# HGRN level products and predicated score copies narrowed to the useful key rows, and extra PE filler transposes in the MoE routing phase

A Trainium2 kernel in raw Bass, reviewed for correctness before it was run.

## The reference

~~~python
import jax, jax.numpy as jnp
from jax import lax
import numpy as np
D_MODEL = 1024
BATCH = 1
SEQ = 256
DEPTH = 2
D_PLE = 256
HEAD_DIM = 64
FOX_WIDTH = D_MODEL // 2
FOX_HEADS = FOX_WIDTH // HEAD_DIM
HGRN_WIDTH = D_MODEL // 2
HGRN_HEADS = HGRN_WIDTH // HEAD_DIM
HGRN_KEY_DIM = HEAD_DIM
HGRN_VAL_DIM = HEAD_DIM
D_MIX = FOX_WIDTH + HGRN_WIDTH
IN_SPLIT_SIZES = (FOX_WIDTH, FOX_WIDTH, FOX_WIDTH, FOX_HEADS, HGRN_WIDTH, HGRN_WIDTH, HGRN_WIDTH, HGRN_WIDTH)
D_IN = sum(IN_SPLIT_SIZES)
IN_SPLIT_IDX = tuple(int(v) for v in np.cumsum(IN_SPLIT_SIZES)[:-1])
Q_BLOCK = 128
CHUNK = 64
D_FF = 2816
N_EXPERTS = 8
TOP_K = 2
D_EXPERT = 3584
N_DENSE = (DEPTH + 1) // 2
N_MOE = DEPTH // 2
EPS = 1e-6
kernel_name = "hybrid_fox_hgrn2_moe_ple_trunk"
def rmsnorm(x, gain):
    xf = x.astype(jnp.float32)
    y = xf * lax.rsqrt(jnp.mean(xf * xf, axis=-1, keepdims=True) + EPS)
    return (y * gain.astype(jnp.float32)).astype(x.dtype)
def head_rmsnorm(x, gain, n_heads):
    b, s, w = x.shape
    xh = x.reshape(b, s, n_heads, w // n_heads)
    return rmsnorm(xh, gain.reshape(n_heads, w // n_heads)).reshape(b, s, w)
def forgetting_attention(q, k, v, fgate_logit, fgate_bias):
    b, s, _ = q.shape
    h, dh = FOX_HEADS, HEAD_DIM
    q = q.reshape(b, s, h, dh)
    k = k.reshape(b, s, h, dh)
    v = v.reshape(b, s, h, dh)
    log_f = jax.nn.log_sigmoid(fgate_logit.astype(jnp.float32) + fgate_bias.astype(jnp.float32))
    c = jnp.cumsum(log_f, axis=1).transpose(0, 2, 1)
    nb = s // Q_BLOCK
    q_blocks = q.reshape(b, nb, Q_BLOCK, h, dh).transpose(1, 0, 3, 2, 4)
    c_blocks = c.reshape(b, h, nb, Q_BLOCK).transpose(2, 0, 1, 3)
    starts = jnp.arange(nb, dtype=jnp.int32) * Q_BLOCK
    k_pos = jnp.arange(s, dtype=jnp.int32)
    scale = dh ** -0.5
    def attend_block(args):
        q_blk, c_blk, start = args
        logits = jnp.einsum('bhqd,bkhd->bhqk', q_blk, k, preferred_element_type=jnp.float32) * scale
        logits = logits + c_blk[..., None] - c[:, :, None, :]
        q_pos = start + jnp.arange(Q_BLOCK, dtype=jnp.int32)
        causal = k_pos[None, :] <= q_pos[:, None]
        probs = jax.nn.softmax(jnp.where(causal, logits, -jnp.inf), axis=-1)
        return jnp.einsum('bhqk,bkhd->bqhd', probs.astype(v.dtype), v)
    out = lax.map(attend_block, (q_blocks, c_blocks, starts))
    return out.transpose(1, 0, 2, 3, 4).reshape(b, s, h * dh)
def hgrn2_recurrence(q, f_logit, i_in, lower_bound):
    b, s, _ = q.shape
    h, dk, dv = HGRN_HEADS, HGRN_KEY_DIM, HGRN_VAL_DIM
    f32 = jnp.float32
    lb = lower_bound.astype(f32).reshape(h, dk)
    log_f = jnp.logaddexp(jnp.log(lb), jnp.log1p(-lb) + jax.nn.log_sigmoid(f_logit.astype(f32).reshape(b, s, h, dk)))
    key = -jnp.expm1(log_f)
    nc = s // CHUNK
    def to_chunks(a, d):
        return a.reshape(b, nc, CHUNK, h, d).transpose(1, 0, 3, 2, 4)
    q_c = to_chunks(q.astype(f32), dk)
    k_c = to_chunks(key, dk)
    v_c = to_chunks(i_in.astype(f32), dv)
    b_c = jnp.cumsum(to_chunks(log_f, dk), axis=3)
    causal = jnp.tril(jnp.ones((CHUNK, CHUNK), dtype=bool))[:, :, None]
    def chunk_step(state, inp):
        q_t, k_t, v_t, b_t = inp
        decay = jnp.exp(jnp.where(causal, b_t[:, :, :, None, :] - b_t[:, :, None, :, :], -jnp.inf))
        scores = jnp.einsum('bhtd,bhsd,bhtsd->bhts', q_t, k_t, decay)
        out = jnp.einsum('bhts,bhsv->bhtv', scores, v_t) + jnp.einsum('bhtd,bhdv->bhtv', q_t * jnp.exp(b_t), state)
        b_end = b_t[:, :, -1:, :]
        new_state = jnp.exp(b_end[:, :, 0, :])[..., None] * state + jnp.einsum('bhsd,bhsv->bhdv', k_t * jnp.exp(b_end - b_t), v_t)
        return new_state, out
    state0 = jnp.zeros((b, h, dk, dv), f32)
    _, o = lax.scan(chunk_step, state0, (q_c, k_c, v_c, b_c))
    return o.transpose(1, 0, 3, 2, 4).reshape(b, s, h * dv).astype(q.dtype)
def swiglu(u, w_gate, w_up, w_down):
    return (jax.nn.silu(u @ w_gate) * (u @ w_up)) @ w_down
def moe_swiglu(u, w_router, w_gate, w_up, w_down):
    b, s, d = u.shape
    t = u.reshape(b * s, d)
    logits = jnp.dot(t, w_router, preferred_element_type=jnp.float32)
    top_logit, top_idx = lax.top_k(logits, TOP_K)
    top_w = jax.nn.softmax(top_logit, axis=-1)
    gate = jnp.einsum('tk,tke->te', top_w, jax.nn.one_hot(top_idx, N_EXPERTS, dtype=jnp.float32)).astype(u.dtype)
    out = jnp.zeros_like(t)
    for e in range(N_EXPERTS):
        out = out + gate[:, e:e + 1] * swiglu(t, w_gate[e], w_up[e], w_down[e])
    return out.reshape(b, s, d)
def setup_inputs(seed: int = 0) -> dict:
    key = jax.random.key(seed)
    ks = jax.random.split(key, 21)
    def nrm(k, shape, scale):
        return jax.random.normal(k, shape, jnp.float32) * scale
    def gain(k, shape):
        return 1.0 + nrm(k, shape, 0.02)
    return {
        'x': nrm(ks[0], (BATCH, SEQ, D_MODEL), 1.0),
        'p': nrm(ks[1], (DEPTH, BATCH, SEQ, D_PLE), 1.0),
        'w_in': nrm(ks[2], (DEPTH, D_MODEL, D_IN), D_MODEL ** -0.5),
        'fox_gate_bias': 2.0 + nrm(ks[3], (DEPTH, FOX_HEADS), 0.5),
        'fox_out_gain': gain(ks[4], (DEPTH, FOX_WIDTH)),
        'hgrn_lb_logits': nrm(ks[5], (DEPTH, HGRN_WIDTH), 0.1),
        'hgrn_out_gain': gain(ks[6], (DEPTH, HGRN_WIDTH)),
        'w_out': nrm(ks[7], (DEPTH, D_MIX, D_MODEL), D_MIX ** -0.5),
        'mix_norm_gain': gain(ks[8], (DEPTH, D_MODEL)),
        'ffn_norm_gain': gain(ks[9], (DEPTH, D_MODEL)),
        'ple_norm_gain': gain(ks[10], (DEPTH, D_MODEL)),
        'w_ffn_gate': nrm(ks[11], (N_DENSE, D_MODEL, D_FF), D_MODEL ** -0.5),
        'w_ffn_up': nrm(ks[12], (N_DENSE, D_MODEL, D_FF), D_MODEL ** -0.5),
        'w_ffn_down': nrm(ks[13], (N_DENSE, D_FF, D_MODEL), D_FF ** -0.5),
        'w_router': nrm(ks[14], (N_MOE, D_MODEL, N_EXPERTS), D_MODEL ** -0.5),
        'w_exp_gate': nrm(ks[15], (N_MOE, N_EXPERTS, D_MODEL, D_EXPERT), D_MODEL ** -0.5),
        'w_exp_up': nrm(ks[16], (N_MOE, N_EXPERTS, D_MODEL, D_EXPERT), D_MODEL ** -0.5),
        'w_exp_down': nrm(ks[17], (N_MOE, N_EXPERTS, D_EXPERT, D_MODEL), D_EXPERT ** -0.5),
        'w_ple': nrm(ks[18], (DEPTH, D_PLE, D_MODEL), D_PLE ** -0.5),
        'w_ple_gate': nrm(ks[19], (DEPTH, D_MODEL, D_MODEL), D_MODEL ** -0.5),
        'final_norm_gain': gain(ks[20], (D_MODEL,)),
    }
def reference(x, p, w_in, fox_gate_bias, fox_out_gain, hgrn_lb_logits, hgrn_out_gain, w_out, mix_norm_gain, ffn_norm_gain, ple_norm_gain, w_ffn_gate, w_ffn_up, w_ffn_down, w_router, w_exp_gate, w_exp_up, w_exp_down, w_ple, w_ple_gate, final_norm_gain):
    lb_cum = jnp.cumsum(jax.nn.softmax(hgrn_lb_logits.astype(jnp.float32), axis=0), axis=0)
    lower_bounds = lb_cum - lb_cum[0:1]
    h = x
    for i in range(DEPTH):
        u = rmsnorm(h, mix_norm_gain[i])
        z = u @ w_in[i]
        fq, fk, fv, fg, hq, hf, hi, hg = jnp.split(z, IN_SPLIT_IDX, axis=-1)
        a_out = head_rmsnorm(forgetting_attention(fq, fk, fv, fg, fox_gate_bias[i]), fox_out_gain[i], FOX_HEADS)
        r_out = head_rmsnorm(hgrn2_recurrence(hq, hf, hi, lower_bounds[i]), hgrn_out_gain[i], HGRN_HEADS) * jax.nn.silu(hg)
        h = h + jnp.concatenate([a_out, r_out], axis=-1) @ w_out[i]
        u = rmsnorm(h, ffn_norm_gain[i])
        j = i // 2
        if i % 2 == 0:
            h = h + swiglu(u, w_ffn_gate[j], w_ffn_up[j], w_ffn_down[j])
        else:
            h = h + moe_swiglu(u, w_router[j], w_exp_gate[j], w_exp_up[j], w_exp_down[j])
        u = rmsnorm(h, ple_norm_gain[i])
        h = h + (p[i] @ w_ple[i]) * jax.nn.sigmoid(u @ w_ple_gate[i])
    return rmsnorm(h, final_norm_gain)
_drawn_inputs = setup_inputs
def setup_inputs(seed=0):
    import zlib
    import numpy as np
    out = dict(_drawn_inputs(seed))
    spreads = {}
    factors = {'hgrn_out_gain': 4.846,
     'ple_norm_gain': 40.115,
     'final_norm_gain': 25.621,
     'ffn_norm_gain': 2.877,
     'fox_out_gain': 2.723}
    for name, (base, spread) in spreads.items():
        noise = np.random.default_rng([zlib.crc32(name.encode()), seed]).standard_normal(out[name].shape)
        drawn = base * np.exp(spread * noise) if base else spread * noise
        out[name] = __import__('jax').numpy.asarray(drawn.astype(out[name].dtype))
    for name, factor in factors.items():
        out[name] = (out[name] * factor).astype(out[name].dtype)
    return out
~~~

## The kernel before

This version passed the check below.

Parts that the change does not touch are left out, as marked.

~~~python
from contextlib import ExitStack
import concourse.bass as bass
from concourse import mybir
P = 128
DEPTH = 2
SEQ = 256
TT = SEQ // P
D = 1024
KT = D // P
DPLE = 256
PKT = DPLE // P
HD = 64
NH = 8
W = NH * HD
NP = NH // 2
DIN = 7 * W + NH
DFF = 2816
NE = 8
DEX = 3584
NC = 512
HALF = KT // 2
CHUNK = HALF * NC
RAW = 7
SPLIT = 6
LEAD = 4
FFR = (DFF + NC - 1) // NC
EXR = DEX // NC
OVER = (2 * SEQ) // (P + 1)
FIELDS = 7
ITEMS = NE + OVER
EPS = 1e-6
NEG = -1.0e30
LEVELS = [1, 2, 4, 8, 16, 32, 64]
NL = len(LEVELS) + 1
STEPS = len(LEVELS) + 3
ALU = mybir.AluOpType
ACT = mybir.ActivationFunctionType
F32 = mybir.dt.float32
F32R = mybir.dt.float32r
I32 = mybir.dt.int32
U32 = mybir.dt.uint32
AX = mybir.AxisListType.X
COL = dict(fq=0, fk=W, fv=2 * W, fg=3 * W, hq=3 * W + NH, hf=4 * W + NH, hi=5 * W + NH, hg=6 * W + NH)
IN_ORDER = ["hg", "hf", "hq", "fq", "fk", "hi", "fv"]
OUT_ORDER = [(1, 1), (0, 1), (0, 0), (1, 0)]
IN_TRANSPOSED = ["hf", "fq", "fk", "hq"]
ROW_NORM = lambda k: (k % 3) * DEPTH * KT + (k // 3) * KT
GAINS = DEPTH * KT
ROW_FOX = 3 * DEPTH * KT
ROW_HGRN = ROW_FOX + DEPTH * NP
ROW_LB = ROW_HGRN + DEPTH * NP
EXP_ORDER = [("g", 0, 0), ("g", 0, 1), ("u", 0, 0), ("u", 0, 1)]
# ... lines 53 to 56 left out
EXP_LOADS = len(EXP_ORDER)
assert EXP_LOADS % RAW == 0 and EXP_LOADS % SPLIT == 0
def ff_halves(r):
    return 2 if DFF - r * NC >= NC else 1
def static_chunks():
    order = []
    for l in range(DEPTH):
        order += [("in", l, c, hf) for c in IN_ORDER for hf in range(2)]
        order += [("out", l, n, hf) for n, hf in OUT_ORDER]
        if l == 0:
            for r in range(FFR - 1):
                order += [("fg", l, r, hf) for hf in range(2)]
                if r >= 1:
                    order += [("fd", l, r - 1, hf) for hf in range(2)]
                order += [("fu", l, r, hf) for hf in range(2)]
            order += [("fg", l, FFR - 1, 0), ("fu", l, FFR - 1, 0)]
            order += [("fd", l, FFR - 2, hf) for hf in range(2)] + [("fd", l, FFR - 1, 0)]
            order += ple_chunks(l)
    return order
def ple_chunks(l):
    return [("pe", l, 0, 0)] + [("pg", l, n, hf) for n in range(2) for hf in range(2)]
assert ff_halves(FFR - 1) == 1 and all(ff_halves(r) == 2 for r in range(FFR - 1))
QUARTERS = [(0, 0), (0, 1), (1, 0), (1, 1)]
STATIC = static_chunks()
NSTATIC = len(STATIC)
TAIL = ple_chunks(1)
TURN_NORM = [0, 2, 3, 4, 6, 7]
TURN_MIX = [1, 5]
MOE_NORM = 4
def split_before(turn):
    return 4 * turn - (4 if turn > TURN_NORM[MOE_NORM] else 0)
def step_bank(s):
    return 6 if s % 2 == 1 else 4
def decayed_to(s):
    return 1 + 2 * (s - 2)
def done(key):
    return STATIC.index(key) + 1
def trunk(nc, x, p, w_in, fox_gate_bias, fox_out_gain, hgrn_lb_logits, hgrn_out_gain, w_out,
          mix_norm_gain, ffn_norm_gain, ple_norm_gain, w_ffn_gate, w_ffn_up, w_ffn_down, w_router,
          w_exp_gate, w_exp_up, w_exp_down, w_ple, w_ple_gate, final_norm_gain, out):
    ctx = ExitStack()
    with ctx:
        def sb(name, shape, dt=F32):
            return ctx.enter_context(nc.sbuf_tensor(name, shape, dt))
        def sem(name):
            return ctx.enter_context(nc.semaphore(name))
        def sems(name, n):
            return [sem(f"{name}{i}") for i in range(n)]
        raw_at = (nc.sbuf_base + 31) // 32 * 32
        raw = sb("raw", [P, RAW, CHUNK])
        wlo = nc.alloc_sbuf_tensor_at("wlo", [P, RAW, CHUNK], F32R, offset=raw_at)
        whi = sb("whi", [P, SPLIT, CHUNK], F32R)
        h = sb("h", [P, TT, D])
        un = sb("un", [P, TT, D])
        uTh = sb("uTh", [P, KT, SEQ], F32R)
        uTl = sb("uTl", [P, KT, SEQ], F32R)
        hTr_at = (nc.sbuf_base + 31) // 32 * 32
        hTr = sb("hTr", [P, 2, TT * NC], F32R)
        attT = nc.alloc_sbuf_tensor_at("attT", [P, 4, 4, P], F32, offset=hTr_at)
        work_at = (nc.sbuf_base + 31) // 32 * 32
        work = sb("work", [P, 12 * 1024])
        scores = sb("scores", [P, TT, NH, P])
        vec = sb("vec", [P, P])
        rows = sb("rows", [P, P])
        ident = sb("ident", [P, P])
        masks = sb("masks", [P, NL, P])
        causal = sb("causal", [P, P])
        before = sb("before", [P, P])
# ... lines 125 to 158 left out
        cross = region(10240, NH, P)
        keyT = region(7168, NP, SEQ)
        spans, span_at = {}, 8192
        for m in LEVELS[1:]:
            spans[m] = region(span_at, NP * SEQ // m)
            span_at += NP * SEQ // m
# ... lines 165 to 197 left out
        psum = [ctx.enter_context(nc.psum_tensor(f"bank{i}", [P, NC], F32)) for i in range(8)]
# ... lines 199 to 203 left out
        tok = nc.dram_tensor("tok", [SEQ, D], F32).ap()
        ybuf = nc.dram_tensor("ybuf", [2 * SEQ + P, D], F32).ap()
# ... lines 206 to 257 left out
        NN = 3 * DEPTH + 1
# ... lines 259 to 380 left out
        def _(pool):
# ... lines 382 to 394 left out
            nc.gpsimd.memset(ones[:, :], 1.0).then_inc(zeroed, 1)
            nc.gpsimd.memset(scores[:, :, :, :], 0.0).then_inc(zeroed, 1)
            nc.gpsimd.iota(iota[:, :], pattern=[[1, P]], base=0, channel_multiplier=0,
                           allow_small_or_imprecise_dtypes=True).then_inc(consts, 1)
            for t in range(TT):
                nc.gpsimd.iota(row_of[:, t:t + 1], pattern=[[0, 1]], base=2 + 2 * P * t, channel_multiplier=2,
                               allow_small_or_imprecise_dtypes=True).then_inc(rows_known, 1)
            nc.gpsimd.iota(spare, pattern=[[0, 1]], base=2 + 2 * SEQ, channel_multiplier=1,
                           allow_small_or_imprecise_dtypes=True).then_inc(rows_known, 1)
            pool.wait_ge(zeroed, ZEROED)
            nc.gpsimd.affine_select(out=causal[:, :], in_=causal[:, :], compare_op=ALU.is_ge, fill=NEG,
# ... lines 406 to 411 left out
            nc.gpsimd.affine_select(out=pick[:, :, :], in_=pick[:, :, :], compare_op=ALU.not_equal, fill=1.0,
                                    base=-HD, pattern=[[-1, NH], [0, P]], channel_multiplier=1).then_inc(consts, 1)
            nc.gpsimd.affine_select(out=masks[:, NL - 1, :], in_=masks[:, NL - 1, :], compare_op=ALU.not_equal,
                                    fill=1.0, base=0, pattern=[[-1, P]], channel_multiplier=1).then_inc(consts, 1)
            built = 6
            for i, m in enumerate(LEVELS):
                nb = P // (2 * m)
                v = masks[:, i, :].rearrange("p (b u m) -> p b u m", u=2, m=m)[:, :, 1, :]
                nc.gpsimd.affine_select(out=v, in_=v, compare_op=ALU.is_ge, fill=1.0, base=-m,
                                        pattern=[[-2 * m, nb], [0, m]], channel_multiplier=1).then_inc(consts, 1)
                built += 1
                pool.wait_ge(consts, built)
                nc.gpsimd.affine_select(out=v, in_=v, compare_op=ALU.is_ge, fill=0.0, base=0,
                                        pattern=[[-2 * m, nb], [0, m]], channel_multiplier=1).then_inc(consts, 1)
                built += 1
            assert built == CONSTS
# ... lines 428 to 456 left out
        def _(act):
# ... lines 458 to 506 left out
            def head_square(l, j, b, ready, count):
                act.wait_ge(ready, count)
                nc.scalar.activation(sq[:, j % 2, :], bank(b), ACT.Square, scale=HD ** -0.5).then_inc(hsq[l], 1)
            def head_root(l, j):
                c = slice(j * NH, (j + 1) * NH)
# ... lines 512 to 520 left out
            def mixer(l):
                first = STATIC.index(("in", l, "hg", 0))
                def out_of(to, b, func, scale, ready, count):
                    act.wait_ge(ready, count)
                    nc.scalar.activation(to, b, func, scale=scale).then_inc(proj_a[l], 1)
                nc.scalar.preload_act_table(ACT.Silu)
                hi_upto(first + 3)
# ... lines 528 to 531 left out
                for c in range(2):
                    b = bank((3 + c) % 4, 2, SEQ)
                    act.wait_ge(consumed, first + 3 + c)
                    nc.scalar.activation(fT[:, 2 * c:2 * c + 2, :], b, ACT.Sigmoid)
                    nc.scalar.activation(keyT[:, 2 * c:2 * c + 2, :], b, ACT.Sigmoid, scale=-1.0).then_inc(proj_a[l], 1)
                    hi_upto(first + 5 + c)
                nc.scalar.preload_act_table_set("natural_log_exp_and_others")
# ... lines 539 to 556 left out
                for par in range(2):
                    act.wait_ge(lev[l], 2 * (STEPS - 1) + par + 1)
                    nc.scalar.activation(cross[:, par::2, :], bank(step_bank(STEPS - 1) + par, NP, P), ACT.Copy).then_inc(cross_ready[l], 1)
                hi_upto(first + 16)
                out_of(hv[:, 0, :], bank(3), ACT.Copy, 1.0, tile0_in[l], 2)
# ... lines 562 to 584 left out
                if l == 1:
                    act.dma_start(gainrow, ffn_norm_gain[1].rearrange("(a d) -> a d", a=1).to_broadcast([P, D])).then_inc(gainrow_in, 16)
                head_root(l, 2)
                if l == 0:
# ... lines 589 to 715 left out
            nc.scalar.preload_act_table(ACT.Exp)
            act.dma_start(gainrow, ple_norm_gain[1].rearrange("(a d) -> a d", a=1).to_broadcast([P, D])).then_inc(gainrow_in, 16)
            act.dma_start(fgain, final_norm_gain.rearrange("(a d) -> a d", a=1).to_broadcast([P, D])).then_inc(fgain_in, 16)
            act.wait_ge(rdiff, 1)
            nc.scalar.activation(gexp, gdiff, ACT.Exp).then_inc(rexp, 1)
# ... lines 721 to 723 left out
            for q in range(2):
                nc.scalar.activation(ysb[:, q * NC:(q + 1) * NC], ident[:, :].unsqueeze(1).to_broadcast([P, 4, P]), ACT.Copy).then_inc(y_ready, 1)
            act.wait_ge(count_ready, 2)
            n_items = act.value_load(item_expert[0:1, ITEMS:ITEMS + 1], min_val=NE, max_val=ITEMS)
# ... lines 728 to 783 left out
        def _(dve):
            V = nc.vector
# ... lines 786 to 869 left out
            def choose(t):
                c = slice(t * NE, (t + 1) * NE)
                dve.wait_ge(rlog, t + 1)
                link(V.tensor_copy(logit[:, c], bank(t)[:, 0:NE]))
# ... lines 874 to 878 left out
                link(V.tensor_scalar(oh2[:, c], iota[:, 0:NE], topf[:, t * NE + 1:t * NE + 2], None, ALU.is_equal))
            def add_to_h(t, n, of, ready):
                hv_ = h[:, t, n * NC:(n + 1) * NC]
                V.tensor_tensor(hv_, of, hv_, ALU.add).then_inc(ready, 1)
            def halves(v, m):
                f = v.rearrange("p a b -> p (a b)").rearrange("p (b u m) -> p b u m", u=2, m=m)
# ... lines 885 to 892 left out
            def mixer(l):
# ... lines 894 to 896 left out
                if l == 1:
# ... lines 898 to 900 left out
                    for m in range(NP):
                        V.tensor_scalar(keyT[:, m, :], keyT[:, m, :], oml[:, l, m:m + 1], None, ALU.mult).then_inc(
                            key_ready if m == NP - 1 else dchain, 1)
                        chain[0] += 0 if m == NP - 1 else 1
# ... lines 905 to 915 left out
                lo_upto(first + 6)
                for m in LEVELS[:-1]:
                    pair = spans[m].rearrange("p (b u) -> p b u", u=2)
                    link(V.tensor_tensor(spans[2 * m], pair[:, :, 0], pair[:, :, 1], ALU.mult))
# ... lines 920 to 923 left out
                def unit_max(u):
                    t, par, heads = UNITS[u]
                    dve.wait_ge(logits[l], u + 1)
                    n = NC // len(heads)
                    s3 = bank(SBANK[u], len(heads), n)
                    cm = causal[:, :].unsqueeze(1).to_broadcast([P, len(heads), P])
                    link(V.tensor_tensor(s3[:, :, n - P:n], s3[:, :, n - P:n], cm, ALU.add))
                    c0 = t * NH + heads[0]
                    V.tensor_reduce(nmax[:, c0:c0 + 2 * len(heads) - 1:2], s3, AX, ALU.max, negate=True).then_inc(nmax_ready[l], 1)
                def decay(i):
                    m = LEVELS[i]
                    dve.wait_ge(lev[l], 2 * (i + 3))
                    pair = spans[m].rearrange("p (b u) -> p b u", u=2)
                    nb = NP * SEQ // (2 * m)
                    later, earlier = (pair[:, :, k].unsqueeze(2).to_broadcast([P, nb, m]) for k in (1, 0))
                    (_, kl), (qu, _) = halves(keyT, m), halves(qP, m)
                    V.tensor_tensor(kl, kl, later, ALU.mult).then_inc(x_ready[l], 1)
                    V.tensor_tensor(qu, qu, earlier, ALU.mult).then_inc(x_ready[l], 1)
                def take(s):
                    b = step_bank(s)
                    if s >= 1:
                        dve.wait_ge(lev_d[l], 2 * s)
                    for par in range(2):
                        dve.wait_ge(lev[l], 2 * s + par + 1)
                        if s < 2:
                            mask = masks[:, NL - 1, :].bitcast(U32).unsqueeze(1).to_broadcast([P, NP, P])
                            V.copy_predicated(scores[:, s, par::2, :], mask, bank(b + par, NP, P)).then_inc(lev_d[l], 1)
                        else:
                            m = LEVELS[s - 2]
                            nb = P // (2 * m)
                            mask = masks[:, s - 2, :].rearrange("p (b u m) -> p b u m", u=2, m=m)[:, :, 1, :].bitcast(U32)
                            mask = mask.unsqueeze(1).to_broadcast([P, TT * NP, nb, m])
                            to = scores.rearrange("p t h n -> p (t h) n")[:, par::2, :].rearrange("p a (b u m) -> p a b u m", u=2, m=m)[:, :, :, 1, :]
                            of = bank(b + par)[:, 0:TT * NP * HD].rearrange("p (a b m) -> p a b m", a=TT * NP, m=m)
                            V.copy_predicated(to, mask, of).then_inc(lev_d[l], 1)
                def mean_square(j):
                    c = slice(j * NH, (j + 1) * NH)
                    dve.wait_ge(hsq[l], j + 1)
                    link(V.tensor_reduce(hm[:, c], sq[:, j % 2, :].rearrange("p (h d) -> p h d", d=HD), AX, ALU.add))
                    if j >= 2:
                        r = rsum[:, (j - 2) * NH:(j - 1) * NH]
                        dve.wait_ge(probs_ready[l], NH * (j - 1))
                        link(V.scalar_tensor_tensor(ht[:, c], r, EPS, r, ALU.mult, ALU.mult))
                        V.tensor_tensor(hm[:, c], hm[:, c], ht[:, c], ALU.add).then_inc(hms[l], 1)
                    else:
                        V.tensor_scalar(hm[:, c], hm[:, c], EPS, None, ALU.add).then_inc(hms[l], 1)
                def head_norm(j):
                    half, t = 1 - j // 2, j % 2
                    c = slice(j * NH, (j + 1) * NH)
                    dve.wait_ge(hms[l], j + 1)
                    dve.wait_ge(hry[l], j + 1)
                    refine(hm[:, c], hy[:, c], ht[:, c])
                    v = un[:, t, half * W:(half + 1) * W]
                    vt = v.rearrange("p (h d) -> p h d", h=NH)
                    y = hy[:, c].unsqueeze(2).to_broadcast([P, NH, HD])
                    if half == 0:
                        V.tensor_tensor(vt, bank(FOX_BANK[t], NH, HD), y, ALU.mult).then_inc(mix_ready[l], 1)
                    else:
                        link(V.tensor_tensor(vt, bank(HGRN_BANK[t], NH, HD), y, ALU.mult))
                        V.tensor_tensor(v, v, hgate[:, t, :], ALU.mult).then_inc(mix_ready[l], 1)
                def head_part(j):
                    half, t = 1 - j // 2, j % 2
                    return slice(None), slice(4 * half, 4 * half + 4), slice(t * P, (t + 1) * P)
                def head_gained(j):
                    half, t = 1 - j // 2, j % 2
                    row = (ROW_FOX if half == 0 else ROW_HGRN) + l * NP
                    dve.wait_ge(uT_psum, 4 * TURN_MIX[l] + j + 1)
                    g = vec[:, row:row + 4].unsqueeze(2).to_broadcast([P, 4, P])
                    V.tensor_tensor(uT[head_part(j)], bank((FOX_BANK if half == 0 else HGRN_BANK)[t], 4, P), g, ALU.mult).then_inc(tmp_ready, 1)
                def head_rest(j):
# ... lines 994 to 1061 left out
            def add_ple(l, t, n):
                dve.wait_ge(ple_sig[l], 2 * t + n + 1)
                s = slice(n * NC, (n + 1) * NC)
                link(V.tensor_tensor(prod[:, t, s], bank(2 * t + n), sig[:, t, s], ALU.mult))
                V.tensor_tensor(h[:, t, s], h[:, t, s], prod[:, t, s], ALU.add).then_inc(h_ready[3 * l + 3], 1)
# ... lines 1067 to 1242 left out
            def select(i):
                V.tensor_scalar(iitem.unsqueeze(2), items[:, 0:6, bass.ds(i, 1)], 1.0, None, ALU.mult).then_inc(mchain, 1)
                dve.wait_ge(mchain, i * 8)
                choose_slots()
# ... lines 1247 to 1325 left out
            for j, (c0, n) in enumerate(LAST_PARTS):
                dve.wait_ge(ple_sig[1], 4 + j)
                s = slice(c0, c0 + n)
                link(V.tensor_tensor(prod[:, 1, s], bank(3)[:, c0 - NC:c0 - NC + n], sig[:, 1, s], ALU.mult))
                V.tensor_tensor(h[:, 1, s], h[:, 1, s], prod[:, 1, s], ALU.add).then_inc(h_ready[6], 1)
# ... lines 1331 to 1347 left out
        def _(pe):
            T = nc.tensor
# ... lines 1350 to 1352 left out
            def raw(t):
                pe.wait_ge(h_ready[4], 2 * t + 2)
                transposes(t, h)
            def transposes(t, of=un):
                for q in range(2):
                    for c in range(4):
                        last = T.transpose(bank(4 + 2 * t + q, 4, P)[:, c, :], of[:, t, (4 * q + c) * P:(4 * q + c + 1) * P], ident[:, :])
                    last.then_inc(uT_psum, 1)
            def product(o, sth, stl, mvh, mvl, start, stop):
# ... lines 1362 to 1370 left out
            def one_tile(o, w, t, hf, nk):
                wh, wl = w
                s = slice(t * P, (t + 1) * P)
                for k in range(nk):
                    kk = hf * HALF + k
# ... lines 1376 to 1381 left out
            def mixer(l):
# ... lines 1383 to 1393 left out
                def transposed(name, c, between=None):
                    o = bank(begin(), 2, SEQ)
                    wh, wl = arrived(("in", l, name, c))
                    for m in range(2):
                        s = slice(m * P, (m + 1) * P)
                        for k in range(KT):
                            last = product(o[:, m, :], wh[:, k, s], wl[:, k, s], uTh[:, k, :], uTl[:, k, :],
# ... lines 1401 to 1403 left out
                    last.then_inc(consumed, 1)
                def quarter(name, b, t, hf):
                    last = one_tile(bank(b), arrived(("in", l, name, hf)), t, hf, HALF)
                    if t == TT - 1:
                        last.then_inc(consumed, 1)
                    elif hf == 1:
                        last.then_inc(tile0_in[l], 1)
                def forget(c0, n):
                    pe.wait_ge(wfg_in[l], 32)
                    for k in range(KT):
                        last = T.matmul(bank(2)[:, c0:c0 + n], wfg[:, k, :], uT[:, k, c0:c0 + n], start=k == 0, stop=k == KT - 1)
                    if c0 + n == SEQ:
                        last.then_inc(fgp, 1)
                def step(s):
                    b0 = step_bank(s)
                    if s == 0:
                        pe.wait_ge(proj_a[l], 6)
                        if l == 1:
                            pe.wait_ge(key_ready, 1)
                    elif s >= 2:
                        pe.wait_ge(x_ready[l], decayed_to(s))
                        pe.wait_ge(lev_d[l], 2 * (s - 1))
                    if 2 <= s < STEPS - 1:
                        m = LEVELS[s - 2]
                        for t in range(TT):
                            for hp in range(NP):
                                for par in range(2):
                                    b = bank(b0 + par, TT * NP, HD)
                                    r = slice(par * HD, (par + 1) * HD)
                                    later = qP[r, hp, t * P:(t + 1) * P].rearrange("p (b u m) -> p b u m", u=2, m=m)[:, :, 1, :]
                                    last = T.matmul(b[:, t * NP + hp, :], keyT[r, hp, t * P:(t + 1) * P], later, start=True, stop=True)
                                    if t == TT - 1 and hp == NP - 1:
                                        last.then_inc(lev[l], 1)
                        return
                    right, ts_, tt_ = (hqT, s, s) if s < 2 else (qP, 0, 1)
                    for hp in range(NP):
                        for par in range(2):
                            b = bank(b0 + par, NP, P)
                            r = slice(par * HD, (par + 1) * HD)
                            last = T.matmul(b[:, hp, :], keyT[r, hp, ts_ * P:(ts_ + 1) * P],
                                            right[r, hp, tt_ * P:(tt_ + 1) * P], start=True, stop=True)
                            if hp == NP - 1:
                                last.then_inc(lev[l], 1)
                def pair_logits(i):
                    if i == 0:
                        pe.wait_ge(consts, CONSTS)
                        pe.wait_ge(negc_ready[l], 1)
                        pe.wait_ge(proj_a[l], 10)
                        pe.wait_ge(lev_d[l], 2 * (STEPS - 1))
                    if i == 1:
                        pe.wait_ge(cross_ready[l], 2)
                        pe.wait_ge(negl_ready, l + 1)
                    if i == 2:
                        pe.wait_ge(pT_ready[l], 2)
                    u0 = 2 * i
                    t, _, some = UNITS[u0]
                    n = NC // len(some)
                    for j in range(len(some)):
                        both = []
                        for u in (u0, u0 + 1):
                            both.append((bank(SBANK[u])[:, j * n:(j + 1) * n], slice(UNITS[u][1] * HD, (UNITS[u][1] + 1) * HD), UNITS[u][2][j]))
                        for o, r, hd in both:
                            T.matmul(o, qT[r, hd // 2, t * P:(t + 1) * P], kT[r, hd // 2, 0:n], start=True, stop=False)
                        for o, r, hd in both:
                            if t == 0:
                                last = T.matmul(o, pickr[r, hd, :].bitcast(F32), negc[r, 0:n], start=False, stop=True)
                            else:
                                T.matmul(o, pickr[r, hd, :], negr[r, 0, 0:n], start=False, stop=False)
                                last = T.matmul(o, pickr[r, hd, :], negr[r, 1, 0:n], start=False, stop=True)
                            if j == len(some) - 1:
                                last.then_inc(logits[l], 1)
# ... lines 1475 to 1480 left out
                def attend(t):
# ... lines 1482 to 1484 left out
                    for u in ((0, 1) if t == 0 else (2, 3, 4, 5)):
                        for i, hd in enumerate(UNITS[u][2]):
                            for kt in range(nk):
                                last = T.matmul(bank(FOX_BANK[t])[:, hd * HD:(hd + 1) * HD], probsT[u][:, i * nk + kt, :],
                                                fv[:, kt, hd * HD:(hd + 1) * HD], start=kt == 0, stop=kt == nk - 1)
                    last.then_inc(fox_o[l], 1)
                def recur(t):
# ... lines 1492 to 1495 left out
                    for hd in range(NH):
                        o = bank(HGRN_BANK[t])[:, hd * HD:(hd + 1) * HD]
                        if t == 1:
                            T.matmul(o, cross[:, hd, :], hv[:, 0, hd * HD:(hd + 1) * HD], start=True, stop=False)
                        last = T.matmul(o, scores[:, t, hd, :], hv[:, t, hd * HD:(hd + 1) * HD], start=t == 0, stop=True)
                    last.then_inc(hgrn_o[l], 1)
                def head_turn(j):
# ... lines 1503 to 1509 left out
                def out_part(n, hf, t):
                    pe.wait_ge(uT_ready, split_before(TURN_MIX[l]) + 2 * (1 - hf) + t + 1)
                    wh, wl = arrived(("out", l, n, hf))
                    s = slice(t * P, (t + 1) * P)
                    for k in range(HALF):
                        kk = hf * HALF + k
# ... lines 1516 to 1521 left out
                def first_tiles(b):
# ... lines 1523 to 1529 left out
                    pe.wait_ge(hi_a, 1)
                    some(0, 0, uTh, wh0, start=True)
                    norm(0, 1)
                    pe.wait_ge(uT_ready, 1)
# ... lines 1534 to 1548 left out
                    pe.wait_ge(lo_ready, 2)
                    some(0, 1, uTh, wl1, stop=True).then_inc(tile0_in[l], 1)
                    some(1, 1, uTh, wl1)
                    pe.wait_ge(uT_ready, 3)
                    some(1, 0, uTl, wh0).then_inc(consumed, 1)
                    pe.wait_ge(uT_ready, 4)
                    some(1, 1, uTl, wh1, stop=True).then_inc(consumed, 1)
                turn = TURN_NORM[3 * l]
                if l == 1:
# ... lines 1558 to 1667 left out
            def turn_hidden(r):
                for t in range(TT):
# ... lines 1670 to 1672 left out
                    last.then_inc(ffT_ps, 1)
            def down_part(w, t, cc, c, of, start, stop):
                wh, wl = w
                for n in range(2):
                    s = slice(n * NC, (n + 1) * NC)
                    last = product(bank(4 + 2 * t + n), of[0][:, t, cc, :], of[1][:, t, cc, :], wh[:, c, s], wl[:, c, s],
                                   start=start, stop=stop)
                return last
# ... lines 1681 to 1705 left out
            L = FFR - 1
# ... lines 1707 to 1734 left out
            pe.wait_ge(pT_rd[0], 1)
            for t in range(TT):
                embed(0, arrived(PLE0[0]), t)
            gated(0, lambda k: arrived(PLE0[k]), lambda: norm(3, 0))
            mixer(1)
            def warm(n):
                for _ in range(n):
                    T.transpose(bank(2)[:, 0:P], ident[:, :], ident[:, :])
            pe.wait_ge(small_in, 48)
            def scores_of(t):
                for k in range(KT):
                    if t == 1 and k == 0:
                        pe.wait_ge(turned_q0, 1)
                    elif t == 0 and k == 0:
                        pe.wait_ge(tmp_ready, 4 * TURN_NORM[MOE_NORM] + 2)
                    elif t == 1 and k == HALF:
                        pe.wait_ge(tmp_ready, 4 * TURN_NORM[MOE_NORM] + 3)
                    last = T.matmul(bank(t)[:, 0:NE], uT[:, k, t * P:(t + 1) * P], wr[:, k, :], start=k == 0, stop=k == KT - 1)
                last.then_inc(rlog, 1)
            scores_of(0)
            raw(1)
            warm(4)
            scores_of(1)
            one = ones[:, 0:P]
            s0, s1 = selected[:, 0:NE], selected[:, NE:2 * NE]
            pe.wait_ge(sel_count, 1)
            T.matmul(bank(RANKS)[:, 0:NE], before[:, :], s0, start=True, stop=True)
            T.matmul(bank(RANKS)[:, NE:2 * NE], one, s0, start=True, stop=False)
            T.matmul(bank(COUNTS)[:, 0:NE], one, s0, start=True, stop=False)
            turn_p(1)
            pe.wait_ge(sel_count, 2)
            T.matmul(bank(RANKS)[:, NE:2 * NE], before[:, :], s1, start=False, stop=True).then_inc(ranks, 1)
            T.matmul(bank(COUNTS)[:, 0:NE], one, s1, start=False, stop=True).then_inc(ranks, 1)
            def rows_of_item(i, b, s):
                pe.wait_ge(sel_ready, i * 2 + 2)
                for t in range(TT):
                    last = T.matmul(bank(b)[:, 0:2], s[:, t, :], iitem[:, 2 + t:5 + t:2], start=t == 0, stop=t == TT - 1)
                last.then_inc(row_ps, 1)
            def turn_tokens(i):
                pe.wait_ge(xg_in, i * 16)
                for q in range(2):
                    for c in range(4):
                        k = 4 * q + c
                        last = T.transpose(bank(TOKENS[q], 4, P)[:, c, :], xg[:, k * P:(k + 1) * P], ident[:, :])
                    last.then_inc(xT_ps, 1)
            def first_tokens(part, q, banks, done_):
                for c in range(4):
                    for t in range(TT):
                        last = T.matmul(bank(banks[q], 4, P)[:, c, :], half_rows[part][t][:, 4 * q + c, :], first_sel[:, t, :], start=t == 0, stop=t == TT - 1)
                last.then_inc(done_, 1)
            pe.wait_ge(sel_ready, 2)
            pe.wait_ge(rows_hi, 2)
            first_tokens(0, 0, TOKENS, xT_ps)
            first_tokens(0, 1, TOKENS, xT_ps)
            pe.wait_ge(rows_lo, 2)
            first_tokens(1, 0, FIRST_LOW, low_ps)
            pe.wait_ge(count_ready, 2)
            n_items = pe.value_load(item_expert[0:1, ITEMS:ITEMS + 1], min_val=NE, max_val=ITEMS)
            pe.wait_ge(rows_lo, 3)
            first_tokens(1, 1, FIRST_LOW, low_ps)
            pe.wait_ge(pT_rd[1], 1)
            pe.wait_ge(first_rows, 1)
            rows_of_item(0, RANKS_ROW, first_sel.bitcast(F32))
            with pe.Fori(0, n_items) as i:
                def chunk_in(n, k):
                    pe.wait_ge(lo_ready, i * EXP_LOADS + (NSTATIC + n + 1))
                    return parts(NSTATIC + n, k)
                def turn(r):
                    pe.wait_ge(exh_ready, i * EXR + (r + 1))
                    for c in range(4):
                        last = T.transpose(bank(4, 4, P)[:, c, :], exh[r % 2][:, c * P:(c + 1) * P], ident[:, :])
                    last.then_inc(exT_ps, 1)
                for n, (kind, r, hf) in enumerate(EXP_ORDER):
                    if n < 2:
                        pe.wait_ge(euh_ready, i * 2 + (n + 1))
                        pe.wait_ge(eul_ready, i * 2 + (n + 1))
                    if kind == "d":
                        if hf == 0:
                            pe.wait_ge(exT_ready, i * EXR + (r + 1))
                        if r == 0 and hf == 0:
                            pe.wait_ge(y_ready, i * 2 + 2)
                        wh, wl = chunk_in(n, 2)
                        end = n == EXP_LOADS - 1
                        for c, q in [(c, q) for c in range(2) for q in range(2)]:
                            cc = 2 * hf + c
                            s = slice(q * NC, (q + 1) * NC)
                            last = product(bank(5 + q), exhT[r % 2][0][:, cc, :], exhT[r % 2][1][:, cc, :], wh[:, c, s], wl[:, c, s],
                                           start=r == 0 and cc == 0, stop=end and c == 1)
# ... lines 1823 to 1845 left out
            for t in range(TT):
                for q in range(2):
                    if t == 0:
                        pe.wait_ge(y_ready, n_items * 2 + (1 + q))
                    T.matmul(bank(LAST_BANK[t][q]), slot_of[:, t, :], ysb[:, q * NC:(q + 1) * NC], start=True, stop=True).then_inc(last_y, 1)
            embed(1, tail_in(0), 0)
            norm(5, 0)
# ... lines 1853 to 1855 left out
            for j, (c0, n) in enumerate(LAST_PARTS):
                for hf in range(2):
                    wh, wl = tail_in(3 + hf)
                    for k in range(HALF):
                        kk = hf * HALF + k
                        c = slice(c0 - NC, c0 - NC + n)
                        last = product(bank(LAST_GATE[j])[:, 0:n], uTh[:, kk, P:2 * P], uTl[:, kk, P:2 * P], wh[:, k, c], wl[:, k, c],
                                       start=kk == 0, stop=kk == KT - 1)
                last.then_inc(last_gate, 1)
UNITS = [(0, 0, [0, 2, 4, 6]), (0, 1, [1, 3, 5, 7]),
         (1, 0, [0, 2]), (1, 1, [1, 3]), (1, 0, [4, 6]), (1, 1, [5, 7])]
SBANK = [4, 5, 6, 7, 4, 5]
FOX_BANK = [6, 7]
HGRN_BANK = [3, 0]
P_BANK = [0, 2]
RANKS = 5
RANKS_ROW = 5
COUNTS = 4
FIRST_LOW = [6, 1]
PUT_AT = 6
GATES_AT = 9
OVER_AT = 14
LAST_UP = EXP_ORDER.index(("u", EXR - 1, 1))
SELECT_AT = LAST_UP - 12
TOKENS = [7, 3]
LAST_GATE = [7, 4]
LAST_PARTS = [(NC, NC // 2), (NC + NC // 2, NC // 2)]
LAST_BANK = [[4, 5], [7, 6]]
ZEROED = 6
CONSTS = 6 + 2 * len(LEVELS)
_INS = ['x', 'p', 'w_in', 'fox_gate_bias', 'fox_out_gain', 'hgrn_lb_logits', 'hgrn_out_gain', 'w_out',
        'mix_norm_gain', 'ffn_norm_gain', 'ple_norm_gain', 'w_ffn_gate', 'w_ffn_up', 'w_ffn_down', 'w_router',
        'w_exp_gate', 'w_exp_up', 'w_exp_down', 'w_ple', 'w_ple_gate', 'final_norm_gain']
_OUTS = [((1, SEQ, D), 'float32')]
def kernel(**inputs):
# ... lines 1891 to 1896 left out
    for name in _INS:
        a = _np.ascontiguousarray(inputs[name])
        arrays[f"in_{name}_dram"] = a
        args.append(nc.dram_tensor(f"in_{name}_dram", a.shape, _mybir.dt.from_np(a.dtype), kind="ExternalInput").ap())
    for i, (shape, dtype) in enumerate(_OUTS):
        dt = _mybir.dt.from_np(_np.dtype(dtype))
        args.append(nc.dram_tensor(f"out_{i}_dram", shape, dt, kind="ExternalOutput").ap())
# ... lines 1904 to 1908 left out
~~~

## The change

In the level-by-level HGRN score computation, a level of span m never needs the last m keys of a 128-key tile. The stationary operand, the PSUM output and the DVE predicated copy are therefore cut to `P - m` rows through a helper, `early_keys`. In the MoE routing phase the PE waits for the top-2 selection and the slot tables, so two bursts of identity transposes (`warm(12)` and `warm(8)`) are added to keep the array clock up before the ranking and token-gather matmuls.

~~~diff
--- before.py
+++ after.py
@@ -86,8 +86,10 @@
 def split_before(turn):
     return 4 * turn - (4 if turn > TURN_NORM[MOE_NORM] else 0)
 def step_bank(s):
     return 6 if s % 2 == 1 else 4
+def early_keys(s):
+    return P - LEVELS[s - 2]
 def decayed_to(s):
     return 1 + 2 * (s - 2)
 def done(key):
     return STATIC.index(key) + 1
@@ -950,12 +952,13 @@
                             V.copy_predicated(scores[:, s, par::2, :], mask, bank(b + par, NP, P)).then_inc(lev_d[l], 1)
                         else:
                             m = LEVELS[s - 2]
                             nb = P // (2 * m)
-                            mask = masks[:, s - 2, :].rearrange("p (b u m) -> p b u m", u=2, m=m)[:, :, 1, :].bitcast(U32)
-                            mask = mask.unsqueeze(1).to_broadcast([P, TT * NP, nb, m])
-                            to = scores.rearrange("p t h n -> p (t h) n")[:, par::2, :].rearrange("p a (b u m) -> p a b u m", u=2, m=m)[:, :, :, 1, :]
-                            of = bank(b + par)[:, 0:TT * NP * HD].rearrange("p (a b m) -> p a b m", a=TT * NP, m=m)
+                            keys = slice(0, early_keys(s))
+                            mask = masks[keys, s - 2, :].rearrange("p (b u m) -> p b u m", u=2, m=m)[:, :, 1, :].bitcast(U32)
+                            mask = mask.unsqueeze(1).to_broadcast([early_keys(s), TT * NP, nb, m])
+                            to = scores[keys].rearrange("p t h n -> p (t h) n")[:, par::2, :].rearrange("p a (b u m) -> p a b u m", u=2, m=m)[:, :, :, 1, :]
+                            of = bank(b + par)[keys, 0:TT * NP * HD].rearrange("p (a b m) -> p a b m", a=TT * NP, m=m)
                             V.copy_predicated(to, mask, of).then_inc(lev_d[l], 1)
                 def mean_square(j):
                     c = slice(j * NH, (j + 1) * NH)
                     dve.wait_ge(hsq[l], j + 1)
@@ -1430,9 +1433,9 @@
                                 for par in range(2):
                                     b = bank(b0 + par, TT * NP, HD)
                                     r = slice(par * HD, (par + 1) * HD)
                                     later = qP[r, hp, t * P:(t + 1) * P].rearrange("p (b u m) -> p b u m", u=2, m=m)[:, :, 1, :]
-                                    last = T.matmul(b[:, t * NP + hp, :], keyT[r, hp, t * P:(t + 1) * P], later, start=True, stop=True)
+                                    last = T.matmul(b[0:early_keys(s), t * NP + hp, :], keyT[r, hp, t * P:t * P + early_keys(s)], later, start=True, stop=True)
                                     if t == TT - 1 and hp == NP - 1:
                                         last.then_inc(lev[l], 1)
                         return
                     right, ts_, tt_ = (hqT, s, s) if s < 2 else (qP, 0, 1)
@@ -1761,8 +1764,9 @@
             T.matmul(bank(RANKS)[:, 0:NE], before[:, :], s0, start=True, stop=True)
             T.matmul(bank(RANKS)[:, NE:2 * NE], one, s0, start=True, stop=False)
             T.matmul(bank(COUNTS)[:, 0:NE], one, s0, start=True, stop=False)
             turn_p(1)
+            warm(12)
             pe.wait_ge(sel_count, 2)
             T.matmul(bank(RANKS)[:, NE:2 * NE], before[:, :], s1, start=False, stop=True).then_inc(ranks, 1)
             T.matmul(bank(COUNTS)[:, 0:NE], one, s1, start=False, stop=True).then_inc(ranks, 1)
             def rows_of_item(i, b, s):
@@ -1781,8 +1785,9 @@
                 for c in range(4):
                     for t in range(TT):
                         last = T.matmul(bank(banks[q], 4, P)[:, c, :], half_rows[part][t][:, 4 * q + c, :], first_sel[:, t, :], start=t == 0, stop=t == TT - 1)
                 last.then_inc(done_, 1)
+            warm(8)
             pe.wait_ge(sel_ready, 2)
             pe.wait_ge(rows_hi, 2)
             first_tokens(0, 0, TOKENS, xT_ps)
             first_tokens(0, 1, TOKENS, xT_ps)
~~~

## The check

The check is the build for the chip, then a run in the instruction-level simulator with its race detector on. The run must end, and the outputs must be finite and agree with the reference within bounds. The ways it can end:

A. it passes
B. a data race: two accesses to the same memory (SBUF, PSUM or DRAM) that nothing orders, a PSUM bank conflict among them
C. a semaphore race: a wait that different increments can meet, or an increment or clear that is not ordered with a wait and can change what the wait sees
D. deadlock or hang: instructions wait on each other for ever, whether the build finds the cycle, the simulator stops, or the run times out
E. NaN or inf turns up in an output or on the way
F. wrong values: finite, but they differ from the reference by more than the check allows
G. a read of memory that was never written or still holds another tile's data, or an access out of bounds
H. the build refuses the kernel: no space, an operand or instruction that the hardware rules do not allow, or a check of the builder such as low-precision accumulation
I. the chip stops the program with an error

## The review, before the run

**Key trimming: coverage.** The mask for level m is built by two `affine_select` calls. The first fills 1.0 where `p < 2mb + m`. The second fills 0.0 where `p < 2mb`. Ones therefore sit at `2mb <= p < 2mb + m`. For the last block, `b = P/(2m) - 1`, the largest such p is `P - m - 1`. `early_keys(s) = P - LEVELS[s - 2]` keeps exactly rows 0..P-m-1, which is 127, 126, 124, 120, 112, 96 and 64 rows. No selected element is lost.

**Key trimming: shapes.** The stationary slice `keyT[r, hp, t * P:t * P + early_keys(s)]` has `P - m` columns, and the output `b[0:early_keys(s), ...]` has `P - m` partitions and 64 columns. On the DVE, `mask`, `to` and `of` all have `[P - m, 8, nb, m]` and start at partition 0. `scores[keys]` is a leading-dimension slice followed by the same rearrange as before. These are safe.

**Key trimming: uninitialised reads and stale rows.** The copy reads only PSUM rows that the narrowed matmuls wrote. Rows of `scores` beyond the cut keep the zero from `memset(scores...)` or are written by another level. The cross step (s = 9) still writes full 128-row, 512-column banks before ACT copies them. Safe.

**Key trimming: order.** `lev`, `lev_d` and `x_ready` have the same increments on the same instructions (two of `lev` per `step` and two of `lev_d` per `take`). The footprints only shrink. The two row halves (`par`) still write different banks, also at K = 64, M = 64. Safe.

**Filler transposes: semaphores.** `warm` neither waits nor increments, so no count moves and no cycle can appear.

**Filler transposes: PSUM.** This is the doubtful place. `warm` writes `bank(2)[:, 0:P]`. The old call, `warm(4)`, ran before `scores_of(1)`, when bank 2 was idle. The new `warm(12)` stands directly after `turn_p(1)`.

`P_BANK = [0, 2]`, and `turn_p(1)` transposes layer 1's `p`. That data is `PKT * SEQ = 2 * 256 = 512` fp32 columns, a whole bank, so indexing by layer gives all of bank 2. The body of `turn_p` is not shown. If the list were indexed by tile or by feature block, bank 2 would still hold half of the result.

The consumer must be ACT or DVE, since the Trainium skill's PSUM page allows neither DMA nor GpSimd there. It announces its read through `pT_rd[1]`. The PE waits on that only much later, at `pe.wait_ge(pT_rd[1], 1)` just before `rows_of_item`.

Between `turn_p(1)` and that wait there are now 12 + 8 = 20 identity transposes into columns 0..127 of the same bank. `pe.wait_ge(sel_count, 2)`, `sel_ready` and `rows_hi` concern routing and the hidden rows. No visible line ties any of them to the read of the transposed `p`, and `warm(12)` stands before all three.

The reader is released by the turn's increment, and the PE goes straight on to overwrite. Nothing orders the PE writes after the read. This is a write-after-read race. It is also a same-bank access by two engines, which the skill's PSUM page describes as a collision even at different columns.

If timing let the writes land first, a 128×128 block of transposed `p` would be the identity, and `embed(1, ...)` would give wrong output. The race detector should object before any output is compared.

**Other banks in this region.** RANKS (5) and COUNTS (4) hold open accumulation groups across `warm(12)`. Bank 2 is separate, so their written bits survive. TOKENS (7, 3) and FIRST_LOW (6, 1) are untouched by `warm`.

**Least trust:** `warm(12)` after `turn_p(1)`, then `warm(8)`, both before the wait on `pT_rd[1]`.

Chances: A 8, B 80, C 1, D 1, E 1, F 6, G 1, H 2, I 0.

Forecast: B

## The result

The version failed with a data race.

~~~text
PsumBankConflict: PSUM bank conflict (core 0): Activation READ(bank2) and the earlier PE WRITE(bank2) both use PSUM bank 2, partitions 0-31, and nothing orders them: the earlier instruction is PE instruction #2929 and engine Activation is only synchronized with PE instructions through #2917. Two engines may not access one 2048-byte PSUM bank within the same 32-partition quadrant at the same time, reads included and whether or not their bytes overlap (here partitions 0-127 on PE and 0-127 on Activation): the bank is one single-ported RAM per partition and the hardware does not arbitrate. On trn2 the NEFF runs to completion and NRT reports TRAINIUM_NC_ERROR_TYPE_PSUM_COLLISION (NRT_EXEC_COMPLETED_WITH_ERR, code 1004), a colliding read can return corrupted data and a colliding Activation or DVE write is mostly dropped; measured for every pairing of a PE write, an Activation read or write and a DVE read or write in one block, clean across quadrants and across banks. Order the two with a semaphore wait, or put them on different banks. (neuron-cc's scheduler fences such pairs, in a pass concourse does not run; Tile serializes the accesses to each PSUM bank.)
Prior Instruction I-7387 :  PE Matmult out=[dt.float32@bank2_set:[[512, 128], [1, 128]]] in=[dt.float32@ident_set:[[128, 128], [1, 128]], dt.float32@ident_set:[[128, 128], [1, 128]]] start_tensor_calc=True stop_tensor_calc=True is_transpose=True tile_size=(128, 128) tile_position=(0, 0) 
Current Instruction I-1607 : ACT Activation wait:S[ppT_psum1]>=1 out=[dt.float32r@pT0_55_set:[[512, 128], [1, 512]]] in=[dt.float32@bank2_set:[[512, 128], [1, 512]], 0, 1, 0] func=ActivationFunctionType.Copy  update:S[ppT_hi1]++1
~~~

## The repair

A later version passed the same check. Against the failing version:

~~~diff
--- before.py
+++ after.py
@@ -1734,21 +1734,21 @@
                     last.then_inc(first_down, 1)
                     turn_p(0)
             last.then_inc(consumed, 1)
             PLE0 = ple_chunks(0)
             pe.wait_ge(pT_rd[0], 1)
             for t in range(TT):
                 embed(0, arrived(PLE0[0]), t)
             gated(0, lambda k: arrived(PLE0[k]), lambda: norm(3, 0))
             mixer(1)
-            def warm(n):
+            def warm(n, b=2):
                 for _ in range(n):
-                    T.transpose(bank(2)[:, 0:P], ident[:, :], ident[:, :])
+                    T.transpose(bank(b)[:, 0:P], ident[:, :], ident[:, :])
             pe.wait_ge(small_in, 48)
             def scores_of(t):
                 for k in range(KT):
                     if t == 1 and k == 0:
                         pe.wait_ge(turned_q0, 1)
                     elif t == 0 and k == 0:
                         pe.wait_ge(tmp_ready, 4 * TURN_NORM[MOE_NORM] + 2)
                     elif t == 1 and k == HALF:
                         pe.wait_ge(tmp_ready, 4 * TURN_NORM[MOE_NORM] + 3)
@@ -1759,19 +1759,19 @@
             warm(4)
             scores_of(1)
             one = ones[:, 0:P]
             s0, s1 = selected[:, 0:NE], selected[:, NE:2 * NE]
             pe.wait_ge(sel_count, 1)
             T.matmul(bank(RANKS)[:, 0:NE], before[:, :], s0, start=True, stop=True)
             T.matmul(bank(RANKS)[:, NE:2 * NE], one, s0, start=True, stop=False)
             T.matmul(bank(COUNTS)[:, 0:NE], one, s0, start=True, stop=False)
             turn_p(1)
-            warm(12)
+            warm(12, 0)
             pe.wait_ge(sel_count, 2)
             T.matmul(bank(RANKS)[:, NE:2 * NE], before[:, :], s1, start=False, stop=True).then_inc(ranks, 1)
             T.matmul(bank(COUNTS)[:, 0:NE], one, s1, start=False, stop=True).then_inc(ranks, 1)
             def rows_of_item(i, b, s):
                 pe.wait_ge(sel_ready, i * 2 + 2)
                 for t in range(TT):
                     last = T.matmul(bank(b)[:, 0:2], s[:, t, :], iitem[:, 2 + t:5 + t:2], start=t == 0, stop=t == TT - 1)
                 last.then_inc(row_ps, 1)
             def turn_tokens(i):
@@ -1780,19 +1780,19 @@
                     for c in range(4):
                         k = 4 * q + c
                         last = T.transpose(bank(TOKENS[q], 4, P)[:, c, :], xg[:, k * P:(k + 1) * P], ident[:, :])
                     last.then_inc(xT_ps, 1)
             def first_tokens(part, q, banks, done_):
                 for c in range(4):
                     for t in range(TT):
                         last = T.matmul(bank(banks[q], 4, P)[:, c, :], half_rows[part][t][:, 4 * q + c, :], first_sel[:, t, :], start=t == 0, stop=t == TT - 1)
                 last.then_inc(done_, 1)
-            warm(8)
+            warm(8, 0)
             pe.wait_ge(sel_ready, 2)
             pe.wait_ge(rows_hi, 2)
             first_tokens(0, 0, TOKENS, xT_ps)
             first_tokens(0, 1, TOKENS, xT_ps)
             pe.wait_ge(rows_lo, 2)
             first_tokens(1, 0, FIRST_LOW, low_ps)
             pe.wait_ge(count_ready, 2)
             n_items = pe.value_load(item_expert[0:1, ITEMS:ITEMS + 1], min_val=NE, max_val=ITEMS)
             pe.wait_ge(rows_lo, 3)
~~~

## Which parts matter

Each of these was run through the same check:

- only the part of the repair at lines 1743 to 1745 (from `def warm(n):`) of the failing version: failed with a data race, as before
- the repair without its part at lines 1768 to 1768 (from `warm(12)`) of the failing version: failed with a data race, as before
- the repair without its part at lines 1789 to 1789 (from `warm(8)`) of the failing version: failed with a data race ("PsumBankConflict: PSUM bank conflict (core 0): PE WRITE(bank2) and the earlier Activation READ(bank2) both use PSUM bank 2, partitions 0-31, and nothing orders them: the earlier instruction is Activation instruction #279 and engine PE is only synchronized with Activation instructions through #276. Two engines may not access one 2048-byte PSUM bank within the same 32-partition quadrant at the same time, reads included and whether or not their bytes overlap (here partitions 0-127 on Activation and 0-127 on PE): the bank is one single-ported RAM per partiti")

## Why

`turn_p(1)` transposes layer 1's `p` into PSUM bank 2, and ACT copies it out. The failing instruction is that copy: it waits on `S[ppT_psum1]>=1`, reads `bank2_set:[[512, 128], [1, 512]]` and writes `pT0_55_set`. It reads the whole bank, which fits `P_BANK = [0, 2]` and 2 × 256 = 512 columns.

The change puts `warm(12)` directly after `turn_p(1)`. In this version `warm` always writes `bank(2)[:, 0:P]`. The semaphore on which ACT waits orders the copy after the turn only. It says nothing about PE instructions issued later.

PE does not wait for ACT before the fillers. After `turn_p(1)` it goes straight into twelve identity transposes over columns 0 to 127 of the bank that ACT is about to read.

The message gives the same picture. The prior instruction is a PE transpose of `ident` by `ident` into bank 2, #2929, and ACT knows of PE only through #2917. The gap is 12. If consecutive numbers are consecutive transposes, #2917 is the end of the turn and #2929 the twelfth filler. The numbering is not otherwise shown.

The checker calls the PE write the earlier access. If that was also the order of execution, 128 of the 512 columns already held the identity. No run compared those values.

`warm(8)` has the same fault in the other direction. With `warm(12)` moved to bank 0 and `warm(8)` left alone, the check reports a PE write to bank 2 after an ACT read. PE is synchronized with ACT only through #276, and the read is #279. So the one wait between the two calls, on `sel_count` at 2, does not cover the ACT read. The visible wait `pe.wait_ge(pT_rd[1], 1)` comes only later, before `rows_of_item`.

The repair gives `warm` a bank argument and calls `warm(12, 0)` and `warm(8, 0)`. Both calls are needed: leaving out either one still gives a data race. The new signature alone changes nothing, because its default is still bank 2. It is needed only so that the calls can name bank 0.

This is a cure. No visible line reads a filler result, and after the repair no visible PE instruction writes bank 2 between `turn_p(1)` and the wait on `pT_rd[1]`. The earlier `warm(4)` stays on bank 2. It runs before the turn on the same engine, and the repaired version passes with it.

Bank 0 last held `scores_of(0)` in the visible code, which DVE copies out in `choose(0)`. PE passes `pe.wait_ge(sel_count, 1)` before the first filler on bank 0. The line that raises `sel_count` is left out, so that ordering is inferred. The passing run shows that no conflict on bank 0 was found.

The narrowing to `early_keys(s)` has nothing to do with the failure. The repair does not touch it, and the later version passes with it.

The evidence does not show which instruction raises `pT_rd[1]`, nor whether a second engine reads bank 2. Moving the fillers behind that wait might also work, but it was not run.

## On a chip

It can do harm on a chip. The PSUM page of the Trainium skill says that a PE write and an ACT read in one bank and quadrant at once raise a collision error, after which the run ends with status 1004, and that the read mostly gets wrong data. Even without an overlap in time, the code lets the fillers replace part of the transposed `p` with the identity before it is copied out.

## The review in hindsight

The forecast was right, and so was the place. The deciding step set the bank written by `warm` beside `P_BANK = [0, 2]`, then looked for a PE wait on the reader between `turn_p(1)` and the fillers. It found that the only one, `pe.wait_ge(pT_rd[1], 1)`, comes too late. The review put both fillers before that wait, and the run with `warm(12)` moved and `warm(8)` left on bank 2 confirmed the second as well. The 512-column count agrees with the access in the tool message.

One step was asserted rather than shown: "It announces its read through `pT_rd[1]`." The ACT instruction in the message updates `S[ppT_hi1]`, and no line shown links that semaphore to `pT_rd`. The conclusion does not depend on it, because PE waits on neither between the turn and the fillers in the visible code.

## What to carry to other kernels

A filler matmul or transpose whose result nobody reads is still a PSUM write, so when one is added or moved, look up the last use of its target bank on each engine and find the wait that orders that use before it. A semaphore that releases a reader after a producer does not hold the producer's engine back from writing the bank again. A helper that is safe at one call site can be unsafe at the next, so check each call by itself: here two calls raced, and fixing one left the other. Compare by bank and 32-partition quadrant, not by column.
